# A change to a kernel

A Trainium2 kernel in raw Bass. Each change is traced through the code before it is run; then its result is given, and at the end why.

## The inputs

From the reference program:

~~~python
D_MODEL = 2048
BATCH = 1
SEQ = 256
DEPTH = 1
HEAD_DIM = 128
N_HEADS = D_MODEL // HEAD_DIM
N_FOX_HEADS = N_HEADS // 2
N_NSA_HEADS = N_HEADS - N_FOX_HEADS
NSA_GROUP = 4
NSA_KV_HEADS = N_NSA_HEADS // NSA_GROUP
D_MIX = (N_FOX_HEADS + N_NSA_HEADS) * HEAD_DIM
CMP_BLOCK = 32
CMP_STRIDE = 16
SLC_BLOCK = 64
SLC_TOPK = 16
WINDOW = 512
Q_BLOCK = 128
D_FF = -(-8 * D_MODEL // (3 * 256)) * 256
RMS_EPS = 1e-6
NEG_INF = -1e30
FORCE_SCORE = 1e9
FOX_W = N_FOX_HEADS * HEAD_DIM
NSA_W = N_NSA_HEADS * HEAD_DIM
KV_W = NSA_KV_HEADS * HEAD_DIM
IN_SPLITS = (FOX_W, FOX_W, FOX_W, N_FOX_HEADS, NSA_W, KV_W, KV_W, KV_W, KV_W, KV_W, KV_W, 3 * N_NSA_HEADS)
IN_WIDTH = sum(IN_SPLITS)
N_ATTN_HEADS = 8
ATTN_WIDTH = N_ATTN_HEADS * HEAD_DIM
N_CONV_GROUPS = 8
CONV_CH = N_CONV_GROUPS * HEAD_DIM
MIX_WIDTH = ATTN_WIDTH + CONV_CH
IN_COLS = 3 * ATTN_WIDTH + 2 * CONV_CH
CONV_K = 31
MOBA_BLOCK = 256
MOBA_TOPK = 3
Q_CHUNK = 128
N_MOD = 6
LN_EPS = 1e-5
NEG_INF_2 = -1e30
def setup_inputs(seed=0):
    out = dict(first_inputs(seed))
    for name, value in second_inputs(seed + 1).items():
        if name != "x":
            out[name + "_2"] = value
    return out
def setup_inputs(seed=0):
    import zlib
    import numpy as np
    out = dict(_drawn_inputs(seed))
    spreads = {}
    factors = {'attn_norm': 4.545,
     'fox_q_norm': 8.0,
     'fox_k_norm': 8.0,
     'nsa_q_norm': 8.0,
     'cmp_k_norm': 8.0,
     'slc_k_norm': 8.0,
     'win_k_norm': 8.0,
     'cmp_pos_k': 28.553,
     'cmp_pos_v': 7.786,
     'ffn_norm': 3.858,
     'mix_pre_g_2': 8.0,
     'mix_post_g_2': 181.127,
     'conv_b_2': 57.04,
     'conv_ln_g_2': 171.843,
     'conv_ln_b_2': 179.377,
     'ffn_pre_g_2': 182.105,
     'ffn_post_g_2': 200.0}
    for name, (base, spread) in spreads.items():
        noise = np.random.default_rng([zlib.crc32(name.encode()), seed]).standard_normal(out[name].shape)
        drawn = base * np.exp(spread * noise) if base else spread * noise
        out[name] = __import__('jax').numpy.asarray(drawn.astype(out[name].dtype))
    for name, factor in factors.items():
        out[name] = (out[name] * factor).astype(out[name].dtype)
    return out
~~~

## The kernel

This version passes the check below. Parts that the changes do not touch are left out, as marked.

~~~python
def build_two_blocks(nc, io, out):
    import concourse.bass as bass
    from concourse import mybir
    from contextlib import ExitStack
    import itertools
    F32, F32R = mybir.dt.float32, mybir.dt.float32r
    ACT = mybir.ActivationFunctionType
    ALU = mybir.AluOpType
    AX = mybir.AxisListType
    P = 128
    T, D = io["x"].shape[1], io["x"].shape[2]
    TT = T // P
    KD = D // P
    FF = io["w_gate"].shape[2]
    HD = io["fox_q_norm"].shape[1]
    FOX_H = io["fox_forget_bias"].shape[1]
    NSA_H, NSA_G = 8, 2
    HPG = NSA_H // NSA_G
    CW = 512
    HPC = CW // HD
    KPU = 2
    NU = KD // KPU
    RAW_SLOTS, SPLIT_SLOTS = 4, 4
    SCALE = HD ** -0.5
    CMP_STRIDE, CMP_BLOCK = 16, io["cmp_pos_k"].shape[1]
    N_CMP = T // CMP_STRIDE - 1
    CONV_K, CONV_CH = io["conv_w_2"].shape[1], io["conv_w_2"].shape[2]
# ... lines 28 to 30 left out
    def wview(name):
        return io[name][0].rearrange("(k p) n -> p k n", p=P)
    W = {n: wview(n) for n in ("w_in", "w_out", "w_gate", "w_up", "w_down",
                               "w_in_2", "w_out_2", "w_gate_2", "w_up_2", "w_down_2", "ada_w_2")}
    def at(base, r, stride):
        return base if r is None else r * stride + base
    pos = {"C": 0, "U": 0, "R": 0, "A": 0}
    pending = []
    def chunk(w, n0, st, prev=None, k0=0, nu=NU, n_step=0, ada=None, **more):
        c = dict(w=w, n0=n0, n_step=n_step, st=st, prev=prev, k0=k0, nu=nu, C=pos["C"], U=pos["U"],
                 R=pos["R"], ada=None, keep=pending.pop() if pending else None, **more)
        if ada is not None and ada["half"] == 1:
            pending.append(dict(kind=ada["kind"], dst=ada["dst"], row=ada["row"]))
        if ada is not None:
            c["ada"] = dict(ada, A=pos["A"])
            pos["A"] += 4
        pos["C"] += 1
        pos["U"] += nu
        pos["R"] += nu
# ... lines 50 to 54 left out
    N_SMALL = FOX_H + 3 * NSA_H
# ... lines 56 to 62 left out
    for n0, cons in IN1:
        S_IN1.append(chunk("w_in", n0, "act", prev))
# ... lines 65 to 68 left out
    R_CMP = pos["R"]
    N_CMPU = 2 * 4
    ADA_AT = (1, 2, 5, 6)
    ADA_LATE = (4, 5, 6, 7)
    ADA_FIRST = (2, 3, 4, 5)
    EARLY = 4
    pos["R"] += N_CMPU
    U_CMP = pos["U"]
    ada_blk, n_row, n_col = [0], [0], [0]
    def ada_pair(kind, col, dst, step=0, n=1):
        b = ada_blk[0]
        ada_blk[0] += n
        count = n_col if kind == "col" else n_row
        i = count[0]
        count[0] += n
        return [dict(kind=kind, col=col, dst=dst, blk=b, row=i, half=h, step=step) for h in range(2)]
    def out_pairs(w, dst, prev, ada, first):
        got = []
        for p in range(2):
            a = ada[p] or [None, None]
# ... lines 89 to 96 stand in the diff
    def ffn(tag, dst, ada_list, f, prev=None):
        steps, pair0 = [], f * (FF // CW)
        groups = [4, 4, 3]
        assert sum(groups) * CW == FF
        done = 0
        al = list(ada_list)
        for g, n in enumerate(groups):
            def pair(j, trips, prev):
                a = [None, None]
                if al and al[0] is None:
                    al.pop(0)
                elif al:
                    blocks = [al.pop(0) for _ in range(min(trips, len(al)))]
                    assert len(blocks) == trips
                    st = blocks[1][1] - blocks[0][1] if trips > 1 else 0
                    assert all(blocks[q + 1][1] - blocks[q][1] == st and blocks[q + 1][0] == blocks[q][0]
                               for q in range(trips - 1))
                    a = ada_pair(blocks[0][0], blocks[0][1], blocks[0][2], st, trips)
                col = (done + j) * CW
                q = pair0 + done + j
                a1 = chunk("w_gate" + tag, col, "act", prev, n_step=CW, ada=a[0])
                a2 = chunk("w_up" + tag, col, "act", ("gate", q), n_step=CW, ada=a[1])
                if trips > 1:
                    for k, m in (("C", 2), ("U", 2 * NU), ("R", 2 * NU)):
                        pos[k] += m * (trips - 1)
                    if a[0]:
                        pos["A"] += 8 * (trips - 1)
# ... lines 124 to 146 left out
            for p in range(2):
# ... lines 148 to 151 left out
                for h in range(2):
                    m = 2 * p + h
                    steps.append(chunk("w_down" + tag, m * CW, "mid", prev, k0=4 * done, nu=kc // KPU, ada=a[h],
# ... lines 155 to 184 left out
    for i, (n0, cons) in enumerate(IN2):
# ... lines 186 to 200 left out
        S_IN2.append(chunk("w_in_2", n0, "act", prev, conv=cv, products=prods))
# ... lines 202 to 207 left out
    for s_ in S_OUT1 + S_OUT2 + S_FFN2:
# ... lines 209 to 215 left out
    LAST_C = {"in1": C_IN1, "out1": S_OUT1[-1]["C"] + 1, "ffn1": S_FFN1[-1]["C"] + 1,
              "in2": S_IN2[-1]["C"] + 1, "out2": S_OUT2[-1]["C"] + 1, "ffn2": S_FFN2[-1]["C"] + 1}
    LAST_U = {"ffn1": S_FFN1[-1]["U"] + S_FFN1[-1]["nu"], "ffn2": S_FFN2[-1]["U"] + S_FFN2[-1]["nu"], "in1": U_CMP, "out2": S_OUT2[-1]["U"] + NU, "in2": S_IN2[-1]["U"] + NU}
# ... lines 219 to 231 left out
    def note(steps, last):
        for s in steps:
            for trip in range(s.get("loop", 1)):
                for c in s.get("body", [s]):
                    p = c["prev"]
                    C = c["C"] + 2 * trip
# ... lines 238 to 241 left out
    note(S_OUT1, LAST_OUT1)
# ... lines 243 to 267 left out
    with top:
        def sb(name, shape, dt=F32, scope=None, side=None):
            kw = {"side": side} if side else {}
            return (scope or top).enter_context(nc.sbuf_tensor(name, shape, dt, **kw))
        def sem(name):
            return top.enter_context(nc.semaphore(name))
# ... lines 274 to 297 left out
        raw = sb("raw", [P, RAW_SLOTS, KPU, CW])
# ... lines 299 to 309 left out
        norm_scale = sb("norm_scale", [P, 4, KD])
        norm_shift = sb("norm_shift", [P, 4, KD])
        mod_cols = sb("mod_cols", [P, 4 * KD])
        c_act = sb("c_act", [P, KD])
        sq_sum = sb("sq_sum", [P, 6, TT, D // CW])
        mean_sq = sb("mean_sq", [P, 6, TT])
        std = sb("std", [P, 6, TT])
        rstd = sb("rstd", [P, 6, TT])
        head_ss = sb("head_ss", [P, TT * HPC])
        head_std = sb("head_std", [P, TT * HPC])
        head_rstd = sb("head_rstd", [P, TT * HPC])
        ada_bias = sb("ada_bias", [P, CW])
        x_dot_y = sb("x_dot_y", [P, TT, D // CW])
        filler("fill_small", 416 - 4 * TT * (D // CW))
        filler("fill_right", LINE - 32, side="right")
        right = ExitStack()
        act_hi = sb("act_hi", [P, KD, T], F32R, right, "right")
        act_lo = sb("act_lo", [P, KD, T], F32R, right, "right")
        right.close()
        right = ExitStack()
# ... lines 330 to 335 stand in the diff
        right.close()
        right = ExitStack()
        probT2 = sb("probT2", [P, 2, TAB], F32, right, "right")
        conv_sq = sb("conv_sq", [P, CONV_G, T], F32, right, "right")
        conv_rs = sb("conv_rs", [P, T], F32, right, "right")
        right.close()
        right = ExitStack()
        for n_ in ("act_hold_a", "act_hold_b"):
            sb(n_, [P, KD, T], F32, right, "right")
        A = ExitStack()
        heads = {n: sb(n, [P, k, T], F32, A) for n, k in
                 (("fq", FOX_H), ("fk", FOX_H), ("nq", NSA_H), ("kc", NSA_G), ("vc", NSA_G), ("ks", NSA_G),
                  ("kw", NSA_G))}
        vals = {n: sb(n, [P, TT, k, HD], F32, A) for n, k in (("fv", FOX_H), ("vs", NSA_G), ("vw", NSA_G))}
        A1 = ExitStack()
        spread = sb("spread", [P, TT, 2, 4, 32], F32, A1)
        cumT = sb("cumT", [P, 2, T], F32, A1)
        A1.close()
        A1 = ExitStack()
        near = sb("near", [P, FOX_H, P], F32, A1)
# ... lines 356 to 377 left out
        B = ExitStack()
        gate_row1 = sb("gate_row1", [P, D], F32, B)
# ... lines 380 to 390 left out
        conv_tmp = ada_raw[:, :, :, :].rearrange("p a b (c t) -> p (a b c) t", t=T)
        row_min2 = sb("row_min2", [P, 2, TT], F32, Cs)
        row_sum2 = sb("row_sum2", [P, 2, TT], F32, Cs)
        row_inv2 = sb("row_inv2", [P, 2, TT], F32, Cs)
        Cs.close()
        Es = ExitStack()
        ada_t = sb("ada_t", [P, CW], F32, Es)
        col_part = sb("col_part", [P, 2 * N_MOD * CW // 32], F32, Es)
        quads = sb("quads", [P, P], F32, Es)
        Es.close()
        Ds = ExitStack()
        y_acc = sb("y_acc", [P, TT, D], F32, Ds)
        gate_row2 = sb("gate_row2", [P, D], F32, Ds)
        ada_row = sb("ada_row", [P, CW], F32, Ds)
        Ds.close()
        B.close()
        right.close()
        bank = [top.enter_context(nc.psum_tensor(f"bank{i}", [P, CW], F32)) for i in range(8)]
        def acc(C):
            return [bank[2 * (C % 2)], bank[2 * (C % 2) + 1]]
# ... lines 411 to 416 stand in the diff
        X_CUTS = [0, 256] + list(range(CW, D + 1, CW))
        x_loaded = [sem(f"x_loaded{i}") for i in range(len(X_CUTS) - 1)]
        ident_made, gain_loaded, gain_turned, gain_ready = (sem("ident_made"), sem("gain_loaded"),
                                                            sem("gain_turned"), sem("gain_ready"))
        tables_made = sem("tables_made")
        cols_turned, cols_ready = sem("cols_turned"), sem("cols_ready")
        c_ready = sem("c_ready")
        ss_act, ms_ready, std_ready, rstd_ready = (sem("ss_act"), sem("ms_ready"), sem("std_ready"),
                                                   sem("rstd_ready"))
        xn_ready_a, xn_ready_d, xn_turned, full_ready = (sem("xn_ready_a"), sem("xn_ready_d"), sem("xn_turned"),
                                                         sem("full_ready"))
        y_gated, small_folded = sem("y_gated"), sem("small_folded")
        act_hi_done, act_lo_done = sem("act_hi_done"), sem("act_lo_done")
        ws_split_hi, ws_split, small_mm, small_out = (sem("ws_split_hi"), sem("ws_split"), sem("small_mm"),
                                                      sem("small_out"))
        head_sq, head_std_ready = sem("head_sq"), sem("head_std_ready")
        turned, turn_out_a, turn_out_d = sem("turned"), sem("turn_out_a"), sem("turn_out_d")
        glu_sig, glu_ready = sem("glu_sig"), sem("glu_ready")
        sig_ready, h_ready, h_turned = sem("sig_ready"), sem("h_ready"), sem("h_turned")
# ... lines 436 to 439 left out
        gate_loaded = sem("gate_loaded")
# ... lines 441 to 468 left out
        def wait_read(eng, C, r=None):
            key, value = READ[C]
            eng.wait_ge(READ_SEM[key], at(value, r, 2))
        ROWS0 = [(io["attn_norm"][0].rearrange("(k p) -> k p", p=P), 0, KD),
                 (io["ffn_norm"][0].rearrange("(k p) -> k p", p=P), 16, KD),
                 (io["mix_pre_g_2"][0].rearrange("(k p) -> k p", p=P), 32, KD),
                 (io["ffn_pre_g_2"][0].rearrange("(k p) -> k p", p=P), 48, KD),
                 (io["c_2"][0].rearrange("(k p) -> k p", p=P), 64, KD),
                 (io["fox_q_norm"], 80, 1), (io["fox_k_norm"], 81, 1), (io["nsa_q_norm"], 82, 1),
                 (io["cmp_k_norm"], 83, 1), (io["slc_k_norm"], 84, 1), (io["win_k_norm"], 85, 1),
                 (io["conv_b_2"][0].rearrange("(k p) -> k p", p=P), 86, CONV_G),
                 (io["conv_ln_g_2"][0].rearrange("(k p) -> k p", p=P), 94, CONV_G),
                 (io["conv_ln_b_2"][0].rearrange("(k p) -> k p", p=P), 102, CONV_G)]
        N_PARAM = len(ROWS0) - 1 + 4
        block = top.enter_context(nc.Block())
        def keep(eng, prev, t, put, done):
# ... lines 485 to 488 left out
                return src[:, k0 * P:k1 * P].rearrange("p (k t) -> p k t", t=P)
            if kind == "glu":
                o = uT[:, 4 * prev[1]:4 * prev[1] + 4, CONV_K - 1 + t * P:CONV_K - 1 + (t + 1) * P]
                put(o, v(0, 4), 1.0).then_inc(done, 1)
            elif kind == "plain" and prev[1] == "kcvc":
                put(heads["kc"][:, :, cols_t], v(0, 2), 1.0)
                put(heads["vc"][:, :, cols_t], v(2, 4), 1.0).then_inc(done, 1)
            elif kind == "plain":
                g = -SCALE if prev[1] == "mq" else 1.0
                put(heads[prev[1]][:, prev[2]:prev[2] + HPC, cols_t], v(0, 4), g).then_inc(done, 1)
            else:
                k = HPC if kind == "normed" else NSA_G
                gain = {"fq": q_gain[:, 0:1], "fk": cols[:, 81:82], "nq": q_gain[:, 1:2],
                        "ks": cols[:, 84:85], "kw": cols[:, 85:86]}[prev[1]]
                put(heads[prev[1]][:, prev[2]:prev[2] + k, cols_t], v(0, k), gain).then_inc(done, 1)
        def adds_through(n):
            first = sum(1 for g in CONV_POOL if g < 4)
            return n + 1 + (first if PRODUCTS[n][1] < 4 else len(CONV_POOL))
        def cost_of(j):
# ... lines 508 to 513 stand in the diff
                    with eng.Fori(0, s["loop"]) as r:
                        for c in s["body"]:
                            do(c, r)
                else:
                    do(s, None)
        @block.sync
        def _(sp):
            sp.dma_start(rows0[0:KD, :], ROWS0[0][0]).then_inc(gain_loaded, 16)
            for i, (n0, n1) in enumerate(zip(X_CUTS, X_CUTS[1:])):
                for t in range(TT):
                    sp.dma_start(x_res[:, t, n0:n1],
                                 io["x"][0, t * P:(t + 1) * P, n0:n1]).then_inc(x_loaded[i], 16)
                if i < RAW_SLOTS:
                    sp.dma_start(raw[:, i], W["w_in"][:, KPU * i:KPU * i + KPU, 0:CW]).then_inc(raw_loaded[i], 16)
            params = [(rows0[r0:r0 + k, :], src) for src, r0, k in ROWS0[1:]]
            params.append((rows1[0:CMP_BLOCK, :], io["cmp_pos_k"][0]))
            params.append((rows1[CMP_BLOCK:, :], io["cmp_pos_v"][0]))
            params.append((conv_rows[:, :], io["conv_w_2"][0]))
            params.append((forget_bias[:, :], io["fox_forget_bias"][0].partition_broadcast(P)))
            def load_params(i):
                for dst, src in params[3 * i:3 * i + 3]:
                    sp.dma_start(dst, src).then_inc(params_loaded, 16)
            def slot_free(R, r, stride):
                R -= RAW_SLOTS
                if R < 0:
                    return
# ... lines 540 to 546 stand in the diff
                if unit >= 2:
                    sp.wait_ge(ada_used, at(2 * (unit - 1), r, 16))
                if c is S_OUT2[0] and i == 0:
                    sp.wait_ge(conv_pool, N_POOL_CONV)
                k = a["half"] * 8 + 2 * i
                n0 = at(a["col"], r, a["step"])
                sp.dma_start(ada_raw[:, unit % 2], W["ada_w_2"][:, k:k + KPU, bass.ds(n0, CW)]).then_inc(
                    ada_loaded[unit % 2], 16)
                if a["half"] == 0 and i == 0:
                    if unit < 2:
                        sp.wait_ge(tables_made, 2)
                    sp.dma_start(ada_bias[0:1, :], io["ada_b_2"][0:1, bass.ds(n0, CW)]).then_inc(ada_bias_loaded, 16)
            def load(c, r):
                for u in range(c["nu"]):
                    R = c["R"] + u
                    slot_free(R, r, 2 * c["nu"])
                    k = c["k0"] + KPU * u
                    n0 = at(c["n0"], r, c["n_step"])
                    if R < RAW_SLOTS:
                        continue
                    sp.dma_start(raw[:, R % RAW_SLOTS], W[c["w"]][:, k:k + KPU, bass.ds(n0, CW)]).then_inc(
                        raw_loaded[R % RAW_SLOTS], 16)
                    if R < RAW_SLOTS + 6:
                        load_params(R - RAW_SLOTS)
                    ada_at = ADA_LATE if c is S_OUT2[0] else ADA_FIRST if c is S_FFN1[0] else ADA_AT
                    if c["ada"] and u in ada_at:
                        ada_load(c, r, ada_at.index(u))
                if c["ada"] and c["nu"] < 7:
                    ada_load(c, r, 3)
            run(S_IN1, sp, load)
            for j in range(N_CMPU):
                R = R_CMP + j
                slot_free(R, None, 0)
                src = io["cmp_w_k" if j < 4 else "cmp_w_v"][0].rearrange("l d e -> d l e")
                l0 = 8 * (j % 4)
                sp.dma_start(raw[:, R % RAW_SLOTS].rearrange("p a n -> p (a n)").rearrange("p (l e) -> p l e", e=HD),
                             src[:, l0:l0 + 8, :]).then_inc(raw_loaded[R % RAW_SLOTS], 16)
            c0 = S_OUT1[0]
            for u in range(RAW_SLOTS):
                slot_free(c0["R"] + u, None, 0)
# ... lines 587 to 606 stand in the diff
            run(S_FFN1, sp, load)
            run(S_IN2, sp, load)
            run(S_OUT2, sp, load)
            sp.wait_ge(o_lo, N_OUT_1 + 8)
            sp.wait_ge(ln_lo, 2)
            sp.dma_start(gate_row2[:, :], io["ffn_post_g_2"][0].partition_broadcast(P)).then_inc(gate_loaded, 16)
            run(S_FFN2, sp, load)
            for h in range(2):
                sp.wait_ge(x_out, h + 1)
                sp.dma_start(out[0, 0:P, h * D // 2:(h + 1) * D // 2],
                             x_res[:, 0, h * D // 2:(h + 1) * D // 2]).then_inc(out_stored, 16)
            for n, (c0, c1) in enumerate(((0, 1024), (1024, 1536), (1536, D))):
                sp.wait_ge(x_out, 3 + n)
                sp.dma_start(out[0, P:T, c0:c1], x_res[:, 1, c0:c1]).then_inc(out_stored, 16)
            sp.wait_ge(out_stored, 16 * 5)
        @block.gpsimd
        def _(pool):
            n = [0]
            def link(ins):
                n[0] += 1
# ... lines 627 to 665 left out
            for h in range(FOX_H):
                r0 = 32 * (h % 4)
                link(pool.partition_broadcast(tabs[:, h, :], cumT[r0:r0 + 1, h // 4, :]))
# ... lines 669 to 694 left out
            for half in range(2):
                pool.wait_ge(turn_out_a, TURNS.index(("glu", half)) + 1)
                pool.wait_ge(turn_out_d, TURNS.index(("glu", half)) + 1)
# ... lines 698 to 723 left out
        def _(pe):
# ... lines 725 to 736 left out
            def turn_x(i):
# ... lines 738 to 740 left out
                else:
                    wait_read(pe, S_OUT1[j // 2]["C"])
# ... lines 743 to 758 left out
            def in1_gemm(c, r):
                if c is S_IN1[1]:
                    gemm(c, r, after=lambda u: turn_params() if u == 2 else None)
                elif c is S_IN1[3]:
                    gemm(c, r, after=small_gemm)
                elif c is S_IN1[SMALL_OUT + 2]:
                    gemm(c, r, after=lambda u: cum_gemm() if u == 6 else None)
                elif c is S_IN1[-1]:
# ... lines 767 to 769 left out
            def out1_gemm(c, r):
                if c is S_OUT1[3]:
# ... lines 772 to 839 left out
            def consume(prev, C, r):
                if prev is None or prev[0] in ("value", "keep_a", "add", "gate"):
                    return
                if prev[0] == "up":
                    q = prev[1]
                    pe.wait_ge(h_ready, at(2 * q + 2, r, 2))
                    if q >= 1:
                        pe.wait_ge(mid_lo_done, at(2 * q, r, 2))
# ... lines 848 to 852 left out
                i = TURNS.index(prev)
# ... lines 854 to 865 left out
            def products(c, r, u, tiles):
                hi, lo = (act_hi, act_lo) if c["st"] == "act" else (mid_hi, mid_lo)
                A_, nu, U = acc(c["C"]), c["nu"], c["U"] + u
                s = U % SPLIT_SLOTS
                n = HEADS.get(c["C"])
                def part(a, w, stop=False):
                    for kk in range(KPU):
                        k = KPU * u + kk
                        for t in tiles:
                            ins = pe.matmul(A_[t][:, :], a[:, k, t * P:(t + 1) * P], w[:, s, kk, :],
                                            start=(k == 0 and a is hi and w is w_hi),
                                            stop=(stop and k == KPU * nu - 1))
                    return ins
                pe.wait_ge(hi_done, at(U + 1, r, 2 * nu))
                if n is not None:
                    part(hi, w_hi)
                    pe.wait_ge(lo_done, U + 1)
# ... lines 883 to 891 left out
                pe.wait_ge(lo_done, at(U + 1, r, 2 * nu))
                return part(hi, w_lo, stop=True)
            def gemm(c, r, before=lambda u: None, after=lambda u: None, units=None):
                C, nu = c["C"], c["nu"]
                by_tile = {TAIL["C"]: SPLIT_SLOTS}.get(C, 1) if C in BY_TILE else 0
                for u in units or range(nu):
                    if u == 0:
                        if c is S_OUT1[0] or c is S_OUT2[0]:
                            pe.wait_ge(reduced, 2 * (N_JOB1 if c is S_OUT1[0] else len(JOBS)))
# ... lines 901 to 908 left out
                    if c.get("first") == "ffn":
                        pe.wait_ge(mid_lo_done, 2 * (c["pairs"] - (0 if u >= nu - 2 else 1)))
                    before(u)
                    if u < nu - by_tile:
                        products(c, r, u, range(TT)).then_inc(parts_used, 1)
                    elif u == nu - by_tile:
                        for uu in range(u, nu):
                            ins = products(c, None, uu, [0])
                        ins.then_inc(half_done, 1)
                        for uu in range(u, nu):
                            products(c, None, uu, [1]).then_inc(parts_used, 1)
                    after(u)
                    if u == min(4, nu - 4):
# ... lines 922 to 932 left out
            def scores(j, j0):
# ... lines 934 to 937 left out
                for t, c0, n in ((0, 0, P), (1, P, T)):
                    ins = pe.matmul(s[:, c0:c0 + n], q[:, b["h"], t * P:(t + 1) * P], k[:, b["kv"], 0:n],
                                    start=True, stop=True)
                ins.then_inc(scored, 1)
            def first_scores(j0):
                C = (C_IN1 if j0 == 0 else LAST_C["in2"])
# ... lines 944 to 985 left out
            def compress(kind, pieces):
# ... lines 987 to 990 left out
                for j in pieces:
                    R = R_CMP + 4 * kind + j
                    pe.wait_ge(raw_loaded[R % RAW_SLOTS], 16 * (R // RAW_SLOTS + 1))
                    w = raw[:, R % RAW_SLOTS].rearrange("p a n -> p (a n)")
# ... lines 995 to 998 left out
            def compressed(i):
# ... lines 1000 to 1012 left out
                if i in (5, 6):
                    pe.wait_ge(kc_ready, 1)
                    for h in range(4 * (i - 5), 4 * (i - 4)):
                        for t in range(TT):
                            g = h // HPG
                            c0 = (t * NSA_H + h) * 32
                            ins = pe.matmul(MISC[1][:, c0:c0 + 32], heads["nq"][:, h, t * P:(t + 1) * P],
# ... lines 1020 to 1029 left out
                if i in (N_JOB1, N_JOB1 + 1):
                    gemm(S_OUT1[0], None, units=[i - N_JOB1])
# ... lines 1032 to 1034 left out
            gemm(S_OUT1[0], None, units=range(2, NU))
            run(S_OUT1[1:], pe, out1_gemm)
# ... lines 1037 to 1061 left out
        def _(act):
# ... lines 1063 to 1076 left out
            def last_square(prev, C, t):
                _, dst, q, how, i = prev
                if how == "gated_copy":
                    if t == 0:
                        act.wait_ge(half_done, 2)
                    else:
                        act.wait_ge(parts_used, LAST_U["out2"])
# ... lines 1084 to 1113 left out
            def tile_hi(i):
                act.wait_ge(xn_turned, i + 1)
                for c in range(KPU):
                    k = KPU * (i % NU) + c
                    ins = act.activation(act_hi[:, k, :], TURN[i % 2][:, c * T:(c + 1) * T], ACT.Copy,
                                         scale=norm_scale[:, i // NU, k:k + 1])
                ins.then_inc(act_hi_done, 1)
            def load_small(part):
                o, n0, n1 = ((o_ff, 0, FOX_H), (o_gt, FOX_H, N_SMALL))[part]
                act.dma_start(w_small[:, :, n0:n1], W["w_in"][:, :, o:o + n1 - n0]).then_inc(small_loaded, 16)
            def in1_split(c, r):
# ... lines 1125 to 1127 left out
                def after(u):
# ... lines 1129 to 1141 left out
                    if c is S_IN1[2] and u == 2:
                        act.wait_ge(small_loaded, 32)
                        act.activation(ws[:, :, 0, :], w_small[:, :, :], ACT.Copy).then_inc(ws_split_hi, 1)
# ... lines 1145 to 1147 left out
            def out1_split(c, r):
                split(c, r, after=lambda u: tile_hi(NU + u - 4) if c is S_OUT1[3] and u >= 4 else None)
# ... lines 1150 to 1159 left out
            def pre(prev, C, r):
# ... lines 1161 to 1164 left out
                if kind == "gate":
                    q = prev[1]
                    if q >= 1:
                        act.wait_ge(h_ready, at(2 * q, r, 2))
# ... lines 1169 to 1171 left out
                elif kind == "add" and prev[4] is not None:
# ... lines 1173 to 1180 left out
                elif kind == "value":
                    for t in range(TT):
                        ins = act.activation(vals[prev[1]][:, t, prev[2]:prev[2] + HPC, :].rearrange("p h d -> p (h d)"),
                                             A_[t][:, :], ACT.Copy, scale=rstd[:, 0, t:t + 1] if prev[1] == "fv" else 1.0)
                        if t == TT - 1:
                            ins.then_inc(free, 1)
                elif kind == "keep_a":
                    if prev[1] >= 1:
                        act.wait_ge(glu_ready, 2 * prev[1])
                    for t in range(TT):
                        ins = act.activation(a_keep[:, t, :], A_[t][:, :], ACT.Copy)
                        if t == TT - 1:
                            ins.then_inc(free, 1)
                elif kind == "glu":
                    for t in range(TT):
                        act.activation(zsb[:, t, :], A_[t][:, :], ACT.Sigmoid).then_inc(glu_sig, 1)
                elif kind == "plain":
                    i = TURNS.index(prev)
                    if i >= 1:
                        act.wait_ge(turned, i)
                    for t in range(TT):
                        ins = act.activation(ysb[:, t, :], A_[t][:, :], ACT.Copy,
# ... lines 1203 to 1205 left out
                elif kind in ("normed", "kv"):
                    k = HPC if kind == "normed" else NSA_G
                    m = NORMED.index(prev)
                    for t in range(TT):
                        if kind == "kv":
                            act.activation(vals["vs" if prev[1] == "ks" else "vw"][:, t, :, :].rearrange(
                                "p h d -> p (h d)"), A_[t][:, NSA_G * HD:], ACT.Copy, scale=rstd[:, 0, t:t + 1])
# ... lines 1213 to 1220 left out
            def post(prev, C, r):
                if prev is None or prev[0] in ("value", "keep_a", "add", "gate"):
                    return
                if prev[0] == "up":
                    q = prev[1]
                    k0 = at(prev[2], r, 4)
                    for t in range(TT):
                        act.wait_ge(h_turned, at(2 * q + t + 1, r, 2))
                        act.activation(mid_hi[:, bass.ds(k0, 4), t * P:(t + 1) * P],
                                       TURN[t][:, :].rearrange("p (k t) -> p k t", t=P), ACT.Copy).then_inc(
                            mid_hi_done, 1)
                    return
                i = TURNS.index(prev)
                act.wait_ge(turned, i + 1)
                keep(act, prev, 0, lambda o, s, g: act.activation(o, s, ACT.Copy, scale=g), turn_out_a)
            def product(n):
                k, g = PRODUCTS[n]
                if n == 0 or g // 4 != PRODUCTS[n - 1][1] // 4:
                    act.wait_ge(turn_out_a, TURNS.index(("glu", g // 4)) + 1)
                    act.wait_ge(turn_out_d, TURNS.index(("glu", g // 4)) + 1)
                if n >= N_TMP:
                    act.wait_ge(conv_pool, adds_through(n - N_TMP))
                act.activation(conv_tmp[:, n % N_TMP, :], uT[:, g, k:k + T], ACT.Copy,
                               scale=conv_w_cols[:, g, k:k + 1]).then_inc(conv_prod, 1)
            def split(c, r, before=lambda u: None, units=None, after=lambda u: None):
                prods = list(c.get("products", []))
# ... lines 1247 to 1257 stand in the diff
                    if u == 3:
                        pre(c["prev"], c["C"], r)
                    if u == 5 and c in S_OUT2[1:]:
                        wait_read(act, c["C"] - 1)
                        q = c["prev"][2]
                        for t in range(TT):
                            square(4, t, q, y_acc[:, t, q * CW:(q + 1) * CW])
                    if c is S_IN1[SMALL_OUT] and u == 6:
                        act.wait_ge(cols_ready, 2)
                        act.activation(c_act[:, :], cols[:, 64:64 + KD], ACT.Silu).then_inc(c_ready, 1)
                    if c is S_IN1[SMALL_OUT + 1] and u == 6:
                        act.wait_ge(lf_d, 1)
                        link(act.activation(lf[:, 2], lf[:, 1], ACT.Exp, scale=-1.0))
                        act.activation(lf[:, 3], lf[:, 2], ACT.Ln, bias=consts[:, 2:3]).then_inc(lf_a, 1)
                        act.activation(gate_e[:, :, :], small[:, :, FOX_H:], ACT.Exp, scale=-1.0).then_inc(gate_exp, 1)
                if u == c["nu"] - 1:
                    post(c["prev"], c["C"], r)
            def early_split(c, i, j1):
                if j1 - 3 <= i < j1 - 3 + EARLY:
                    split(c, None, units=[i - (j1 - 3)])
            def attend(j0, j1, probT, row_min, row_sum, hook=lambda i: None):
                for i in range(j0, j1 + 3):
                    if i < j1:
                        for t, c0, n in ((0, 0, P), (1, P, T)):
# ... lines 1282 to 1284 left out
                            act.activation(prob_of(i)[:, c0:c0 + n], cost_of(i)[:, c0:c0 + n], ACT.Exp,
                                           bias=row_min[:, i % 2, t:t + 1], scale=-1.0,
                                           accum_out=row_sum[:, i % 2, t:t + 1]).then_inc(exped, 1)
                    if j0 + 2 <= i < j1 + 2:
# ... lines 1289 to 1292 left out
                        act.activation(probT[:, j % 2, :], bank[j % 2][:, 0:TAB], ACT.Copy).then_inc(p_out, 1)
                    if i >= j0 + 3 and JOBS[i - 3]["last"]:
                        b = JOBS[i - 3]
                        act.wait_ge(pv_done, i - 2)
                        act.activation(mid_hi[:, b["chunk"], :], bank[4 + b["o"] % 2][:, 0:T], ACT.Copy).then_inc(
# ... lines 1298 to 1303 left out
            def compressed(i):
                if i == 1:
                    act.wait_ge(parts_used, LAST_U["in1"])
# ... lines 1307 to 1314 left out
                if i == 11:
                    act.wait_ge(cmp_pT, 1)
                    act.activation(cmp_probT[:, :, :].rearrange("p h t -> p (h t)"), MISC[0][:, :],
                                   ACT.Copy).then_inc(cmp_pT_out, 1)
                early_split(S_OUT1[0], i, N_JOB1)
            attend(0, N_JOB1, probT1, row_min1, row_sum1, compressed)
            split(S_OUT1[0], None, units=range(EARLY, NU))
            run(S_OUT1[1:], act, out1_split)
# ... lines 1323 to 1331 left out
            def layer_norm(i):
                if i == N_JOB1 + 1:
                    act.wait_ge(parts_used, LAST_U["in2"])
# ... lines 1335 to 1347 left out
            def conv_hi(half):
# ... lines 1349 to 1354 left out
                act.activation(mid_hi[:, CONV_G + g0:CONV_G + g1, :], convT[:, g0:g1, :], ACT.Copy).then_inc(
# ... lines 1356 to 1382 left out
        def _(dve):
# ... lines 1384 to 1458 left out
            def gather(u):
                kind, blk, src = ((0, blk_k, "kc"), (1, blk_v, "vc"))[u // 4]
                g, j = u // 2 % 2, u % 2
                n = TURNS.index(("plain", "kcvc", 0)) + 1
# ... lines 1463 to 1508 left out
            def out1_split(c, r):
                split(c, r, after=lambda u: tile_lo(NU + u - 4) if c is S_OUT1[3] and u >= 4 else None)
# ... lines 1511 to 1519 left out
            def pre(prev, C, r):
# ... lines 1521 to 1524 left out
                if kind == "up":
                    q = prev[1]
                    dve.wait_ge(sig_ready, at(2 * q + 2, r, 2))
                    if q >= 1:
                        dve.wait_ge(h_turned, at(2 * q, r, 2))
# ... lines 1530 to 1537 left out
                if kind == "add":
# ... lines 1539 to 1541 left out
                    for t in range(TT):
                        o = d[:, t, cols_n]
                        if how == "gated_copy":
                            dve.wait_ge(ss_act, SQ_AT[i, t, n])
                            ins = dve.tensor_tensor(o, A_[t][:, :], gate_row1[:, cols_n], ALU.mult)
                        elif how == "copy":
# ... lines 1548 to 1562 left out
                if kind in ("normed", "kv"):
                    k = HPC if kind == "normed" else NSA_G
                    m, i = NORMED.index(prev), TURNS.index(prev)
# ... lines 1566 to 1580 left out
                elif kind == "glu":
                    i = TURNS.index(prev)
# ... lines 1583 to 1586 left out
            def post(prev, C, r):
                if prev is None or prev[0] in ("value", "keep_a", "add", "gate"):
                    return
                if prev[0] == "up":
                    q = prev[1]
                    k0 = at(prev[2], r, 4)
                    for t in range(TT):
                        dve.wait_ge(mid_hi_done, at(2 * q + t + 1, r, 2))
# ... lines 1595 to 1599 left out
                dve.wait_ge(turned, TURNS.index(prev) + 1)
                keep(dve, prev, 1, lambda o, s, g: dve.tensor_scalar(o, s, g, None, ALU.mult), turn_out_d)
            conv_n, conv_at = [0], {}
            def conv_step(k, g):
                if k == 0:
                    dve.wait_ge(turn_out_a, TURNS.index(("glu", g // 4)) + 1)
                    dve.wait_ge(turn_out_d, TURNS.index(("glu", g // 4)) + 1)
# ... lines 1607 to 1610 left out
                i = CONV_DVE.index(g)
# ... lines 1612 to 1619 left out
            def ada_step(c, r, i):
                a = c["ada"]
                unit = a["A"] + i
                dve.wait_ge(ada_loaded[unit % 2], at(16 * (unit // 2 + 1), r, 64))
                for kk in range(KPU):
# ... lines 1625 to 1627 left out
                    if k == 0:
                        if a["kind"] == "col":
                            dve.wait_ge(ada_summed, 2)
                        elif a["row"] >= 1:
                            dve.wait_ge(ada_summed, at(a["row"], r, 1))
                        dve.wait_ge(ada_bias_loaded, at(16 * (a["blk"] + 1), r, 16))
                        ins = dve.scalar_tensor_tensor(ada_acc[:, :], w, cc, ada_bias[:, :], ALU.mult, ALU.add)
                    else:
                        dve.wait_ge(ada_used, at(2 * unit + kk, r, 16))
                        ins = dve.scalar_tensor_tensor(ada_acc[:, :], w, cc, ada_acc[:, :], ALU.mult, ALU.add)
                    ins.then_inc(ada_used, 1)
                if a["kind"] == "col" and a["half"] == 1 and i == 3:
                    dve.wait_ge(ada_used, at(2 * unit + 2, r, 16))
                    dve.transpose(ada_t[:, :], ada_acc[:, :]).then_inc(ada_turned, 1)
                    dve.wait_ge(ada_turned, at(a["row"] + 1, r, 1))
                    w_cols = CW // 32
                    dve.tensor_reduce(col_part[:, bass.ds(at(w_cols * a["row"], r, w_cols), w_cols)],
                                      ada_t[:, :].rearrange("p (b i) -> p b i", i=32), AX.X, ALU.add).then_inc(
                        ada_cols, 1)
            def ada_keep(a, r):
                if a["kind"] == "col":
                    return
                dve.wait_ge(ada_summed, at(a["row"] + 1, r, 1))
                row = gate_row1 if a["kind"] == "row" else gate_row2
                o = row[:, bass.ds(at(a["dst"], r, CW), CW)]
                dve.tensor_tensor(o, ada_row[:, :], o, ALU.mult).then_inc(ada_out, 1)
            def mods(half):
                n = 2 * KD
                dve.wait_ge(mods_summed, half + 1)
                for q in range(4):
                    ins = dve.tensor_copy(mod_cols[32 * q:32 * q + 32, half * n:(half + 1) * n],
                                          MISC[0][32 * q:32 * q + 32, 0:4 * n].rearrange("p (n q) -> p n q", q=4)[:, :, q])
                link(ins)
                sh, sc = half * n, half * n + KD
                dve.tensor_copy(norm_shift[:, 2 + half, :], mod_cols[:, sh:sh + KD])
                link(dve.scalar_tensor_tensor(norm_scale[:, 2 + half, :], mod_cols[:, sc:sc + KD], 1.0,
                                              cols[:, (2 + half) * KD:(3 + half) * KD], ALU.add, ALU.mult))
            def split(c, r, before=lambda u: None, after=lambda u: None, units=None):
                nu = c["nu"]
                conv = list(c.get("conv", []))
                for u in units or range(nu):
                    before(u)
                    R, U = c["R"] + u, c["U"] + u
                    dve.wait_ge(hi_done, at(U + 1, r, 2 * nu))
# ... lines 1672 to 1678 stand in the diff
                    for _ in range(-(-len(conv) // (nu - u))):
                        conv_step(*conv.pop(0))
                    ada_at = ADA_AT
                    if c is S_OUT1[0] or c is S_OUT2[0]:
                        ada_at = ADA_LATE
                    if c is S_FFN1[0]:
                        ada_at = ADA_FIRST
                    if c["ada"] and u in ada_at:
                        ada_step(c, r, ada_at.index(u))
                    if u == 2 and c is S_OUT1[2]:
                        dve.wait_ge(gate_loaded, 16)
                    if u == 7 and (c is MOD_AT or c is S_IN2[1]):
                        mods(0 if c is MOD_AT else 1)
                    if u == 2 and c["keep"]:
                        ada_keep(c["keep"], r)
                    if c is S_IN1[SMALL_OUT + 1] and u == 3:
                        dve.wait_ge(small_mm, 2)
                        dve.tensor_tensor(small[:, :, :], MISC[0][:, 0:TT * N_SMALL].rearrange("p (t n) -> p t n", t=TT),
                                          rstd[:, 0, :].unsqueeze(2).to_broadcast([P, TT, N_SMALL]),
                                          ALU.mult).then_inc(small_out, 1)
# ... lines 1699 to 1724 left out
                if u < nu - 1:
                    return
                if c["ada"] and nu < 7:
# ... lines 1728 to 1732 left out
            def attend(j0, j1, row_min, row_sum, row_inv, hook=lambda i: None):
                for i in range(j0, j1 + 4):
                    if i < j1:
# ... lines 1736 to 1743 left out
                        for t, c0, n in ((0, 0, P), (1, P, T)):
                            dve.tensor_tensor_reduce(cost_of(i)[:, c0:c0 + n], bank[2 + i % 2][:, c0:c0 + n],
# ... lines 1746 to 1749 left out
                    if j0 < i <= j1:
# ... lines 1751 to 1757 left out
                        for t, c0, n in ((0, 0, P), (1, P, T)):
                            dve.tensor_scalar(prob_of(j)[:, c0:c0 + n], prob_of(j)[:, c0:c0 + n],
# ... lines 1760 to 1766 left out
            def last_add(prev, C, t):
# ... lines 1768 to 1771 left out
                else:
                    dve.wait_ge(parts_used, LAST_U["out2" if how == "gated_copy" else "ffn1" if dst == "x" else "ffn2"])
# ... lines 1774 to 1777 left out
                if how == "gated_copy":
                    ins = dve.tensor_tensor(o, A_[t][:, :], gate_row1[:, q * CW:(q + 1) * CW], ALU.mult)
# ... lines 1780 to 1784 left out
                elif how == "gated_copy":
# ... lines 1786 to 1795 left out
            def gated_out(t, c0, c1):
                dve.scalar_tensor_tensor(x_res[:, t, c0:c1], y_acc[:, t, c0:c1], rstd[:, 5, t:t + 1],
                                         x_res[:, t, c0:c1], ALU.mult, ALU.add).then_inc(x_out, 1)
# ... lines 1799 to 1815 left out
            def compressed(i):
                early_split(S_OUT1[0], i, N_JOB1)
# ... lines 1818 to 1857 left out
            split(S_OUT1[0], None, units=range(EARLY, NU))
            run(S_OUT1[1:], dve, out1_split)
# ... lines 1860 to 1924 left out
            dve.wait_ge(gate_loaded, 32)
# ... lines 1926 to 1944 left out
INPUTS = ["x", "attn_norm", "w_in", "fox_forget_bias", "fox_q_norm", "fox_k_norm", "nsa_q_norm", "cmp_k_norm",
          "slc_k_norm", "win_k_norm", "cmp_pos_k", "cmp_pos_v", "cmp_w_k", "cmp_w_v", "w_out", "ffn_norm",
          "w_gate", "w_up", "w_down", "c_2", "ada_w_2", "ada_b_2", "mix_pre_g_2", "mix_post_g_2", "w_in_2",
          "conv_w_2", "conv_b_2", "conv_ln_g_2", "conv_ln_b_2", "w_out_2", "ffn_pre_g_2", "ffn_post_g_2",
          "w_gate_2", "w_up_2", "w_down_2"]
def kernel(**inputs):
# ... lines 1951 to 1955 left out
    arrays, io = {}, {}
    for name in INPUTS:
        a = np.ascontiguousarray(inputs[name])
        arrays[f"in_{name}"] = a
        io[name] = nc.dram_tensor(f"in_{name}", a.shape, mybir.dt.from_np(a.dtype), kind="ExternalInput").ap()
    shape = inputs["x"].shape
    out = nc.dram_tensor("out_x", shape, mybir.dt.float32, kind="ExternalOutput").ap()
    build_two_blocks(nc, io, out)
    r = run_bass_kernel_spmd(nc, [arrays], core_ids=[0])
    return r.results[0]["out_x"]
~~~

## The check

Each version is built for the chip and then run in the instruction-level simulator with its race detector on. The run must end, and the outputs must be finite and agree with the reference within bounds. A version can fail by a data race, a semaphore race, a deadlock, NaN or inf, wrong values, a read of memory that it has not written, or a refusal by the build. The simulator fills memory that was never written with NaN and refuses most reads of bytes that still belong to an earlier tile. The race detector takes semaphore waits and drains, with what follows from them, as order. Queue order serves between TensorE's matmuls and transposes, except in the row-tile case below; on another engine it does not order a compute instruction's write after an earlier compute instruction's read, whatever the distance. It also counts as data races, when nothing orders them, two engines on one PSUM bank and 32-partition quadrant, reads included; two matmuls from different row tiles of one tiling mode into one bank and quadrant; and two Pool instructions in which different Q7 cores both read or both write the same 16 partitions, the cores being counted from each operand's start partition. A wait on an engine's compute instruction covers its earlier compute instructions. Most reads of SBUF or PSUM bytes last written under another tensor's name are refused, padding included.

## Change 1, to the kernel above

~~~diff
--- before.py
+++ after.py
@@ -89,8 +89,11 @@
             for h in range(2):
                 n = 2 * p + h
                 got.append(chunk(w, n * CW, "mid", prev, ada=a[h], first=first if n == 0 else None))
+                if w == "w_out" and n == 0:
+                    pos["R"] -= HELD
                 prev = ("add", dst, n, *(("sum", 1) if dst == "x" else ("gated_copy", 3)))
         return got, prev
+    HELD = 4
     S_OUT1, prev = out_pairs("w_out", "x", None,
                              [ada_pair("row", 4 * CW * 2, 0), ada_pair("row", 4 * CW * 2 + CW, CW)], "mix1")
     LAST_OUT1 = prev
@@ -330,6 +333,7 @@
         cost1 = sb("cost1", [P, 2, TAB], F32, right, "right")
         prob1 = sb("prob1", [P, 2, TAB], F32, right, "right")
         probT1 = sb("probT1", [P, 2, TAB], F32, right, "right")
+        raw_held = sb("raw_held", [P, HELD, KPU, CW], F32, right, "right")
         cmp_cost = sb("cmp_cost", [P, TT * NSA_H, 32], F32, right, "right")
         cmp_prob = sb("cmp_prob", [P, TT * NSA_H, 32], F32, right, "right")
         cmp_probT = sb("cmp_probT", [P, 2, T], F32, right, "right")
@@ -411,6 +415,7 @@
         TURN = [bank[4], bank[5]]
         MISC = [bank[6], bank[7]]
         raw_loaded = [sem(f"raw_loaded{i}") for i in range(RAW_SLOTS)]
+        held_loaded = [sem(f"held_loaded{i}") for i in range(HELD)]
         hi_done, lo_done, parts_used = sem("hi_done"), sem("lo_done"), sem("parts_used")
         acc_free = [sem("acc_free0"), sem("acc_free1")]
         params_loaded, small_loaded = sem("params_loaded"), sem("small_loaded")
@@ -508,6 +513,10 @@
             return (cost1 if FOX_H <= j < N_JOB1 else cost_mid)[:, j % 2, :]
         def prob_of(j):
             return (prob1 if FOX_H <= j < N_JOB1 else prob_mid)[:, j % 2, :]
+        def is_held(c, u):
+            return c is S_OUT1[0] and u >= NU - HELD
+        def raw_of(c, u):
+            return raw_held[:, u - (NU - HELD)] if is_held(c, u) else raw[:, (c["R"] + u) % RAW_SLOTS]
         def run(steps, eng, do):
             for s in steps:
                 if "loop" in s:
@@ -540,7 +549,8 @@
                 if R_CMP <= R < R_CMP + N_CMPU:
                     sp.wait_ge(cmp_used, R - R_CMP + 1)
                 else:
-                    sp.wait_ge(lo_done, at((R if R < R_CMP else R - N_CMPU) + 1, r, stride))
+                    U = R if R < R_CMP else R - N_CMPU if R < S_OUT1[0]["R"] + NU - HELD else R - N_CMPU + HELD
+                    sp.wait_ge(lo_done, at(U + 1, r, stride))
             def ada_load(c, r, i):
                 a = c["ada"]
                 unit = a["A"] + i
@@ -587,20 +597,29 @@
                 sp.dma_start(raw[:, (c0["R"] + u) % RAW_SLOTS],
                              W["w_out"][:, KPU * u:KPU * u + KPU, 0:CW]).then_inc(
                     raw_loaded[(c0["R"] + u) % RAW_SLOTS], 16)
+            sp.wait_ge(parts_used, LAST_U["in1"])
+            for u in range(NU - HELD, NU):
+                sp.dma_start(raw_held[:, u - (NU - HELD)], W["w_out"][:, KPU * u:KPU * u + KPU, 0:CW]).then_inc(
+                    held_loaded[u - (NU - HELD)], 16)
             def load_out1(c, r):
                 if c is c0:
                     sp.wait_ge(scored, FOX_H)
+                    ada_load(c, r, 0)
+                    ada_load(c, r, 1)
+                elif c is S_OUT1[1]:
                     for u in range(c["nu"]):
                         R = c["R"] + u
-                        if u >= RAW_SLOTS:
-                            slot_free(R, r, 0)
-                            sp.dma_start(raw[:, R % RAW_SLOTS],
-                                         W["w_out"][:, KPU * u:KPU * u + KPU, 0:CW]).then_inc(
-                                raw_loaded[R % RAW_SLOTS], 16)
-                        if u in ADA_LATE:
-                            ada_load(c, r, ADA_LATE.index(u))
-                    sp.dma_start(gate_row1[:, :], io["mix_post_g_2"][0].partition_broadcast(P)).then_inc(
-                        gate_loaded, 16)
+                        slot_free(R, r, 0)
+                        sp.dma_start(raw[:, R % RAW_SLOTS],
+                                     W["w_out"][:, KPU * u:KPU * u + KPU, c["n0"]:c["n0"] + CW]).then_inc(
+                            raw_loaded[R % RAW_SLOTS], 16)
+                        if u in (1, 3):
+                            ada_load(c0, r, 2 + u // 2)
+                        if u == 3:
+                            sp.dma_start(gate_row1[:, :], io["mix_post_g_2"][0].partition_broadcast(P)).then_inc(
+                                gate_loaded, 16)
+                        if 3 <= u < 7:
+                            ada_load(c, r, u - 3)
                 else:
                     load(c, r)
             run(S_OUT1, sp, load_out1)
@@ -1247,11 +1266,14 @@
                 for u in units or range(c["nu"]):
                     before(u)
                     R, U = c["R"] + u, c["U"] + u
-                    act.wait_ge(raw_loaded[R % RAW_SLOTS], at(16 * (R // RAW_SLOTS + 1), r, 16 * 2 * c["nu"] // 4))
+                    if is_held(c, u):
+                        act.wait_ge(held_loaded[u - (NU - HELD)], 16)
+                    else:
+                        act.wait_ge(raw_loaded[R % RAW_SLOTS], at(16 * (R // RAW_SLOTS + 1), r, 16 * 2 * c["nu"] // 4))
                     if U >= SPLIT_SLOTS:
                         act.wait_ge(parts_used, at(U - SPLIT_SLOTS + 1, r, 2 * c["nu"]))
                     act.activation(w_hi[:, U % SPLIT_SLOTS].rearrange("p k n -> p (k n)"),
-                                   raw[:, R % RAW_SLOTS].rearrange("p k n -> p (k n)"), ACT.Copy).then_inc(hi_done, 1)
+                                   raw_of(c, u).rearrange("p k n -> p (k n)"), ACT.Copy).then_inc(hi_done, 1)
                     after(u)
                     for _ in range(-(-len(prods) // (c["nu"] - u))):
                         product(prods.pop(0))
@@ -1672,7 +1694,7 @@
                     if U >= SPLIT_SLOTS:
                         dve.wait_ge(parts_used, at(U - SPLIT_SLOTS + 1, r, 2 * nu))
                     dve.tensor_tensor(w_lo[:, U % SPLIT_SLOTS].rearrange("p k n -> p (k n)"),
-                                      raw[:, R % RAW_SLOTS].rearrange("p k n -> p (k n)"),
+                                      raw_of(c, u).rearrange("p k n -> p (k n)"),
                                       w_hi[:, U % SPLIT_SLOTS].bitcast(F32).rearrange("p k n -> p (k n)"),
                                       ALU.subtract).then_inc(lo_done, 1)
                     after(u)
~~~

### Trace

1. Hunks in order.
   - `out_pairs`: after the first `w_out` chunk, `pos["R"] -= HELD`, with `HELD = 4`.
   - Right side: new `raw_held` [P, 4, 2, 512] F32 between `probT1` and `cmp_cost`.
   - Four semaphores, `held_loaded`.
   - Helpers `is_held` and `raw_of`.
   - `slot_free`: new map from R to U.
   - Sync queue: wait on `parts_used`, four held loads, and a rewritten `load_out1` that moves the ada loads and `gate_row1`.
   - ACT and DVE `split`: the source becomes `raw_of(c, u)`, and ACT waits on `held_loaded` for held units.

2. Space and aliasing. `raw_held` is 4*2*512*4 = 16384 bytes. The accesses `c0:c0+n` with (0, 0, 128) and (1, 128, 256) end at 384, so TAB = 384. `cost1`, `prob1` and `probT1` then take 3*3072 = 9216. `cmp_cost`, `cmp_prob` and `cmp_probT` take 2048 each. The sum is 9216+16384+6144 = 31744. `act_hi` plus `act_lo` take 2*16*256*4 = 32768 on the same side, and `act_hold_a/b` reserve the same 32768 while A and B are allocated on the left. The right side therefore grows into no left tensor, and the peak is unchanged.

3. Who owned the `raw_held` bytes before? `act_hi` and `act_lo` did: ACT and DVE write them, PE reads them in the in1 gemms. The load is preceded by `sp.wait_ge(parts_used, LAST_U["in1"])`, and `LAST_U["in1"]` is `U_CMP`, the count after the last in1 unit. Each unit increments `parts_used` by one, by-tile units included, and PE waits for both splits' inputs. A wait on a PE instruction covers earlier ones, the small gemm among them. The DMA write is ordered after the old accesses.

4. Who writes these bytes next? `tile_hi(NU + u - 4)` and `tile_lo` in `S_OUT1[3]` write `act_hi`/`act_lo`. ACT first waits for `xn_turned`, from PE, whose queue already waited for `hi_done` and `lo_done` of all of `S_OUT1[0]`. The reads of `raw_held` by ACT and DVE carry exactly those increments. The held DMAs finished before the ACT reads, since ACT waits for 16 on each semaphore.

5. The `cmp_*` tensors move from offset 9216 to 25600, out of the `act_hi` half into the `act_lo` half. Do their first writes still follow in1? The compression scores come from PE matmuls into MISC issued after in1, and the printed ACT hook at `i == 1` waits for `LAST_U["in1"]`. The DVE lines are left out; data flow from PE orders them. The later `act_lo` writes come behind PE work of the out1 phase, so the probability reads are over.

6. R and U counts. Let R0 = `S_OUT1[0]["R"]` = `R_CMP` + 8 and U0 = R0 - 8. The first chunk owns R0..R0+3 in `raw`; `S_OUT1[1]["R"]` = R0+4, and its U starts at U0+8.
   - First trip, R = R0+4: minus 4 gives R0, below R0+4, so U = U0, wait `lo_done` U0+1. Correct.
   - u = 3: R = R0+7 gives `lo_done` U0+4.
   - u = 4: R = R0+8 gives R0+4, third branch, U = R0+4-8+4 = U0+8, wait U0+9. That is unit 0 of `S_OUT1[1]`.
   - Last, u = 7: wait U0+12, its unit 3.

   The shift of 4 keeps R mod 4, and `16 * (R // 4 + 1)` still counts loads per slot, as exactly four loads vanished, one per slot. Loop strides stay 2*nu for both R and U.

7. Readers of held units. Units 4..7: ACT waits `held_loaded[0..3]` at 16, each semaphore having one DMA. The Trainium skill's DMA page says only the full 16 means all data landed, and 16 is what is awaited. DVE waits `hi_done` U+1 before reading `raw_held`, and thus inherits the load. Both read a [P, 2, 512] F32 slice, the same shape as before. The bytes are wholly written under `raw_held`.

8. Does the sync queue deadlock? The held loads' own wait needs only in1. Then `scored` 8 depends on the earlier loads. Ada units 0 and 1 need no `ada_used`. In `S_OUT1[1]`:
   - u = 1: unit 2 waits `ada_used` 2, given by DVE at c0's unit 4. Its weights are held and unit 0 is loaded.
   - u = 3: unit 3 waits 4, given at c0's unit 5; then `gate_row1`; then unit 4 waits 6, given at c0's unit 6, whose ada unit 2 was sent at u = 1.
   - u = 4: unit 5 waits 8, given at c0's unit 7, using unit 3.
   - u = 5: unit 6 waits 10, given at DVE unit 1 of `S_OUT1[1]`.
   - u = 6: unit 7 waits 12, given at its unit 2.

   DVE consumes units 4..7 at `ADA_AT` = 1, 2, 5, 6; units 6 and 7 are sent without needing DVE's units 5 or 6. No cycle. The `ada_loaded` counts 16*(unit//2+1) hold, since the order 0..7 is kept.

9. `gate_row1` sits on the first 8 KiB of B, where `fq` may lie. It is now issued after `scored` 8, `lo_done` U0+4 and `ada_used` 4, which are the waits it had. DVE first needs it in `S_OUT1[2]` unit 2.

10. Ada loads 0 and 1 lose the `lo_done` U0+1 and U0+2 waits they had. Which bytes does `ada_raw` overlay? Its allocation is in left-out lines. If it follows `gate_row1`, its 8 KiB cover `fk`, and `scored` at `FOX_H` covers every Fox score's read of `fk`. If it lay on `fv` or another tensor still read, a race would follow, but no printed line shows that. `ada_bias` keeps its `tables_made` wait.

11. Chunk contents: `S_OUT1[1]` loads `w_out` rows KPU*u with columns `c["n0"]`, as `load` did; held units use columns 0:CW for u 4..7. Values match.

12. Weighing: the riskiest printed access is the held DMA over the in1 activations, closed by the `parts_used` wait. The earlier `ada_raw` write leans on `scored` alone, with its placement unseen. The slot counts, semaphores and queue order all close, so a pass is forecast, with a data race as the remaining risk.

Verdict before the run: it passes the check (chance of passing: 77 in 100).

### Result

The version passed the check. It also gave the right result on a Trainium2 chip.

## Why change 1 passed

A near version failed with a semaphore race:

~~~text
SemaphoreRace: Activation (I-14047) waits for semaphore $104 held_loaded >= 16, which can be met by SP (I-277) (incremented it to 16) and also by SP (I-280) (incremented it to 64): on hardware the wait may pass after either.
~~~

From that version to this one:

~~~diff
--- before.py
+++ after.py
@@ -416,5 +416,5 @@
         MISC = [bank[6], bank[7]]
         raw_loaded = [sem(f"raw_loaded{i}") for i in range(RAW_SLOTS)]
-        held_loaded = sem("held_loaded")
+        held_loaded = [sem(f"held_loaded{i}") for i in range(HELD)]
         hi_done, lo_done, parts_used = sem("hi_done"), sem("lo_done"), sem("parts_used")
         acc_free = [sem("acc_free0"), sem("acc_free1")]
@@ -601,5 +601,5 @@
             for u in range(NU - HELD, NU):
                 sp.dma_start(raw_held[:, u - (NU - HELD)], W["w_out"][:, KPU * u:KPU * u + KPU, 0:CW]).then_inc(
-                    held_loaded, 16)
+                    held_loaded[u - (NU - HELD)], 16)
             def load_out1(c, r):
                 if c is c0:
@@ -619,6 +619,6 @@
                             sp.dma_start(gate_row1[:, :], io["mix_post_g_2"][0].partition_broadcast(P)).then_inc(
                                 gate_loaded, 16)
-                        if u >= 4:
-                            ada_load(c, r, u - 4)
+                        if 3 <= u < 7:
+                            ada_load(c, r, u - 3)
                 else:
                     load(c, r)
@@ -1268,5 +1268,5 @@
                     R, U = c["R"] + u, c["U"] + u
                     if is_held(c, u):
-                        act.wait_ge(held_loaded, 16 * (u - (NU - HELD) + 1))
+                        act.wait_ge(held_loaded[u - (NU - HELD)], 16)
                     else:
                         act.wait_ge(raw_loaded[R % RAW_SLOTS], at(16 * (R // RAW_SLOTS + 1), r, 16 * 2 * c["nu"] // 4))
~~~

The easiest place to break was the signalling of the four held loads. They are issued back to back on the sync queue, with no wait between them. In the near version all four incremented one `held_loaded`, and ACT waited for `16 * (u - (NU - HELD) + 1)`. The message shows the first such wait, `>= 16`, being met by SP (I-277) and also by SP (I-280), which took the count to 64. The Trainium skill's DMA page gives the same hazard: with two DMAs in flight on one semaphore, a later DMA's engine completions can fill the count before the earlier one has landed, so each in-flight slot needs its own semaphore.

Here `held_loaded[u - (NU - HELD)], 16` gives each of units 4 to 7 its own semaphore, with one DMA and one wait at 16. DVE reads the same bytes behind `hi_done`, so it inherits that wait. The reuse of the `act_hi`/`act_lo` bytes is held by `sp.wait_ge(parts_used, LAST_U["in1"])`.

The near version also placed the second chunk's ada loads at `u >= 4`, now `3 <= u < 7`. The message does not concern that hunk, and no run shown isolates its effect.

The trace in hindsight. The forecast was right. Step 7 decided it: "each semaphore having one DMA", awaited at the full 16. Step 3 closed the byte reuse and step 6 the slot counts; recounted, R0+4, R0+7, R0+8 and R0+11 give `lo_done` U0+1, U0+4, U0+9 and U0+12. Step 12 is off in ranking: it named the held DMA's overwrite as riskiest, while the near version broke on the completion count. Step 5 leaned on DVE lines left out, step 9 on where `fq` "may lie", and step 10 on the unseen placement of `ada_raw`; the pass settles these for the race detector on this build.

To carry over. When a change adds several DMAs issued without waits between them, check that each load awaited separately has its own semaphore; rising thresholds on a shared one do not identify which load has landed.
